# A change to a kernel

A Trainium2 kernel in Tile. Each change is traced through the code before it is run; then its result is given, and at the end why.

## The inputs

From the reference program:

~~~python
D_MODEL = 1024
BATCH = 1
SEQ = 1024
DEPTH = 2
DEC_BATCH = 8
DEC_SEQ = 8
PAST_LEN = 8192
PAGE_SIZE = 128
GLA_HEADS = 4
GLA_DK = D_MODEL // 2
GLA_DV = D_MODEL
GLA_DK_HEAD = GLA_DK // GLA_HEADS
GLA_DV_HEAD = GLA_DV // GLA_HEADS
GATE_RANK = 16
GATE_TAU = 16.0
GLA_CHUNK = 64
WINDOWS = (128, 512, 2048)
DILATIONS = (1, 4, 16)
N_GROUPS = 3
HEAD_DIM = 64
HEADS_PER_GROUP = D_MODEL // HEAD_DIM
KV_HEADS = 4
Q_PER_KV = HEADS_PER_GROUP // KV_HEADS
Q_BLOCK = 128
N_BUCKETS = 32
MAX_EXACT = 16
MAX_DISTANCE = 2048
D_FF = -(-8 * D_MODEL // (3 * 256)) * 256
EPS = 1e-6
kernel_name = 'yoco_gla_dilated_swa_decode_step'
_drawn_inputs = setup_inputs
def setup_inputs(seed: int = 0) -> dict:
    key = jax.random.key(seed)
    ks = jax.random.split(key, 20)
    n_a = DEPTH // 2
    n_b = DEPTH - n_a
    f32 = jnp.float32
    nrm = lambda k, shp, sc: jax.random.normal(k, shp, f32) * sc
    x_prompt = nrm(ks[0], (BATCH, SEQ, D_MODEL), 1.0)
    x_sample = nrm(ks[1], (DEC_BATCH, DEC_SEQ, D_MODEL), 1.0)
    state_gla = nrm(ks[2], (n_a, DEC_BATCH, GLA_HEADS, GLA_DK_HEAD, GLA_DV_HEAD), 0.5)
    cache_win1 = nrm(ks[3], (DEC_BATCH, min(WINDOWS[0], PAST_LEN), 2, KV_HEADS, HEAD_DIM), 1.0)
    cache_win2 = nrm(ks[4], (DEC_BATCH, min(WINDOWS[1], PAST_LEN), 2, KV_HEADS, HEAD_DIM), 1.0)
    cache_win3 = nrm(ks[5], (DEC_BATCH, min(WINDOWS[2], PAST_LEN), 2, KV_HEADS, HEAD_DIM), 1.0)
    norm_g = 1.0 + nrm(ks[6], (DEPTH, 4, D_MODEL), 0.02)
    w_in_a = nrm(ks[7], (n_a, D_MODEL, 2 * GLA_DK + 2 * GLA_DV + GATE_RANK), D_MODEL ** -0.5)
    w_a2 = nrm(ks[8], (n_a, GATE_RANK, GLA_DK), GATE_RANK ** -0.5)
    b_a = nrm(ks[9], (n_a, GLA_DK), 0.1)
    g_onorm = 1.0 + nrm(ks[10], (n_a, GLA_DV_HEAD), 0.02)
    w_o_a = nrm(ks[11], (n_a, GLA_DV, D_MODEL), GLA_DV ** -0.5)
    g_kv = 1.0 + nrm(ks[12], (D_MODEL,), 0.02)
    w_kv = nrm(ks[13], (D_MODEL, N_GROUPS * 2 * KV_HEADS * HEAD_DIM), D_MODEL ** -0.5)
    w_q_b = nrm(ks[14], (n_b, D_MODEL, N_GROUPS * HEADS_PER_GROUP * HEAD_DIM), D_MODEL ** -0.5)
    w_o_b = nrm(ks[15], (n_b, HEADS_PER_GROUP * HEAD_DIM, D_MODEL), (HEADS_PER_GROUP * HEAD_DIM) ** -0.5)
    rel_bias = nrm(ks[16], (N_BUCKETS, N_GROUPS * HEADS_PER_GROUP), 0.1)
    w_gate_up = nrm(ks[17], (DEPTH, D_MODEL, 2 * D_FF), D_MODEL ** -0.5)
    w_down = nrm(ks[18], (DEPTH, D_FF, D_MODEL), D_FF ** -0.5)
    return {'x_prompt': x_prompt, 'x_sample': x_sample, 'state_gla': state_gla,
            'cache_win1': cache_win1, 'cache_win2': cache_win2, 'cache_win3': cache_win3,
            'norm_g': norm_g, 'w_in_a': w_in_a, 'w_a2': w_a2, 'b_a': b_a, 'g_onorm': g_onorm,
            'w_o_a': w_o_a, 'g_kv': g_kv, 'w_kv': w_kv, 'w_q_b': w_q_b, 'w_o_b': w_o_b,
            'rel_bias': rel_bias, 'w_gate_up': w_gate_up, 'w_down': w_down}
def setup_inputs(seed=0):
    import zlib
    import numpy as np
    out = dict(_drawn_inputs(seed))
    spreads = {}
    factors = {'g_kv': 2.885}
    for name, (base, spread) in spreads.items():
        noise = np.random.default_rng([zlib.crc32(name.encode()), seed]).standard_normal(out[name].shape)
        drawn = base * np.exp(spread * noise) if base else spread * noise
        out[name] = __import__('jax').numpy.asarray(drawn.astype(out[name].dtype))
    for name, factor in factors.items():
        out[name] = (out[name] * factor).astype(out[name].dtype)
    return out
~~~

## The kernel

This version passes the check below. Parts that the changes do not touch are left out, as marked.

~~~python
from contextlib import ExitStack
import concourse.bass as bass
import concourse.tile as tile
from concourse import mybir
from concourse._compat import with_exitstack
F32 = mybir.dt.float32
F32R = mybir.dt.float32r
U8 = mybir.dt.uint8
AF = mybir.ActivationFunctionType
ALU = mybir.AluOpType
P = 128
D = 1024
KD = 8
SEQ = 1024
NB = 8
NS = 8
TOK = SEQ + NB * NS
EPS = 1e-6
CH = [(0, 384), (384, 384), (768, 320)]
TT = [[0, 128, 256], [0, 128, 256], [0, 128, 192]]
DFF = 2816
NHC = DFF // P
QSCALE = 128 ** -0.5
LEVELS = [64, 32, 16, 8, 4, 2, 1]
DIL = [1, 4, 16]
# ... lines 26 to 31 stand in the diff
        self.k, self.ahead = k, ahead
        self.plan, self.made, self.at = [], [], 0
    def add(self, src, shape, gain=None, cols=None):
        self.plan.append((src, shape, gain, cols))
        return len(self.plan) - 1
    def _make(self):
        k, nc = self.k, self.k.nc
        src, (a, b), gain, cols = self.plan[len(self.made)]
        n = len(self.made)
        st = k.base.tile([P, D], F32, name=f"ws{n}", tag="ws", bufs=k.nws)
        h = k.base.tile([P, D], F32R, name=f"wh{n}", tag="wh", bufs=k.nw)
        l = k.base.tile([P, D], F32R, name=f"wl{n}", tag="wl", bufs=k.nw)
        v = [t.rearrange("p (a b) -> p a b", b=b) for t in (st, h, l)]
        w = b if cols is None else cols
        with k.tc.high_priority():
            load = nc.sync.dma_start(out=v[0][:, :, :w], in_=src)
            if k.shifts and any(k.u_u[l][3] <= n < k.u_d[l][NHC - 4] for l in range(2)):
                with k.tc.issue_after(load.ins):
                    nc.sync.dma_start(out=k.shifts[0][0], in_=k.shifts[0][1])
                k.shifts.pop(0)
            if cols is not None:
# ... lines 53 to 55 left out
            if gain is None:
# ... lines 57 to 65 left out
        self.made.append((v[1], v[2]))
    def get(self, n):
        while len(self.made) <= min(n + self.ahead, len(self.plan) - 1):
            self._make()
        return self.made[n]
class Kern:
    def __init__(self, ctx, tc, ins, outs, dbg):
        self.ctx, self.tc, self.nc = ctx, tc, tc.nc
# ... lines 74 to 79 stand in the diff
        return f"{s}_{self.n}"
    def ps(self, tag):
        if tag == "mm" and self.three:
            self.turn = (self.turn + 1) % 3
            tag = "mx" if self.turn == 2 else "mm"
        if tag in ("pp", "po"):
            self.turn += 1
            tag = {"pp": "nrm", "po": "mx"}[tag] if self.turn % 2 or not self.free else "mm"
        return self.psum.tile([P, 512], F32, name=self.nm(tag), tag=tag, bufs={"mm": 2, "mx": 1, "aux": 4, "nrm": 1}[tag])
    def U(self, c):
        n = CH[c][1]
        t = "U" if n == 384 else "U2"
        return self.base.tile([P, n], F32R, name=self.nm("u"), tag=t, bufs=32 if n == 384 else 16)
    def Y(self, c, full=False):
        n = 384 if full else CH[c][1]
        t = "Y" if n == 384 else "Y2"
        return self.pool.tile([P, n], F32, name=self.nm("y"), tag=t, bufs=self.bufs[t])
    def T(self, dt=F32):
        return self.pool.tile([P, 384], dt, name=self.nm("t"), tag="T", bufs=self.bufs["T"])
    def H(self, dt=F32):
        return self.pool.tile([P, 384], dt, name=self.nm("h"), tag="H", bufs=self.bufs["H"])
    def small(self, w=4):
        return self.base.tile([P, 8], F32, name=self.nm("s"), tag="small", bufs=12)[:, :w]
# ... lines 103 to 115 stand in the diff
        nt = CH[c][1]
        w = self.W.get(unit)
        for k in range(KD):
            self.mm3(ps[:, :nt], (w[0][:, k, n0:n0 + n], w[1][:, k, n0:n0 + n]),
                     (u[k][c][0][:, :nt], u[k][c][1][:, :nt]), k == 0, k == KD - 1)
    def squares(self, sqs, src, n, k, own=None):
        nc = self.nc
        t = own or self.T()
        nc.scalar.activation(t[:, :n], src, AF.Square)
        if k % 2:
            nc.vector.tensor_add(sqs[-1][:, :n], sqs[-1][:, :n], t[:, :n])
        else:
            sqs.append(t)
    def rstd_col(self, acc, c, width, p):
        nc = self.nc
        accs = acc if isinstance(acc, list) else [acc]
        for x, a in enumerate(accs):
            for j, t0 in enumerate(TT[c]):
                nc.tensor.matmul(p[:, 384 + j:385 + j], lhsT=a[:, t0:t0 + P], rhs=self.ones,
# ... lines 135 to 139 left out
    def rstd(self, acc, c, width):
        p = self.ps("nrm")
        r = self.rstd_col(acc, c, width, p)
        for j, t0 in enumerate(TT[c]):
            self.nc.tensor.transpose(p[:, t0:t0 + P], r[:, j:j + 1].to_broadcast([P, P]), self.ident)
        return p
    def split_u(self, src, c):
        nc, n = self.nc, CH[c][1]
        h, l = self.U(c), self.U(c)
        nc.scalar.activation(h, src[:, :n], AF.Copy)
        nc.vector.tensor_sub(l, src[:, :n], h.bitcast(F32))
        return h, l
    def prenorm(self, u, hs, acc, c, g):
        nc, n = self.nc, CH[c][1]
        rb = self.rstd(acc, c, D)
        for k in range(KD):
            t = self.T()
            if g is None:
                nc.vector.tensor_mul(t[:, :n], hs[k][:, :n], rb[:, :n])
            else:
                nc.vector.scalar_tensor_tensor(
                    out=t[:, :n], in0=hs[k][:, :n], scalar=self.gain(g, k), in1=rb[:, :n],
# ... lines 162 to 165 left out
    def residual(self, c):
        hs = []
# ... lines 168 to 186 left out
    def setup(self):
        nc, tc, ctx = self.nc, self.tc, self.ctx
        self.base = ctx.enter_context(tc.tile_pool(name="base", bufs=1))
        self.psum = ctx.enter_context(tc.tile_pool(name="psum", bufs=1, space=bass.MemoryType.PSUM))
        b = self.base
        self.ident = b.tile([P, P], F32, name="ident")
# ... lines 193 to 218 left out
        def col(src, n0, n=P):
            return W.add(src[:, n0:n0 + n].rearrange("(k p) n -> p k n", p=P), (KD, P), cols=None if n == P else n)
        def col4(src, k0, n0, gain=None):
            return W.add(src[k0 * P:(k0 + 4) * P, n0:n0 + 256].rearrange("(k p) n -> p k n", p=P), (4, 256), gain)
        def col2(src, k0, n0, gain=None):
            return W.add(src[k0 * P:(k0 + 2) * P, n0:n0 + 512].rearrange("(k p) n -> p k n", p=P), (2, 512), gain)
        def row(src, k):
# ... lines 226 to 244 left out
    def ffn_units(self, l, col, row):
# ... lines 246 to 249 left out
        for m in range(NHC // 2):
# ... lines 251 to 253 left out
            for c in (2 * m, 2 * m + 1):
                self.u_d[l][c] = row(dn, c)
    def params(self):
        nc = self.nc
        for x in range(2):
            lm = self.H()
            nc.scalar.dma_start(out=lm, in_=self.i["c_lmask"][:, x * 384:(x + 1) * 384])
            nc.vector.tensor_copy(self.lmask[:, 3 * x:3 * x + 3].rearrange("p l i -> p (l i)"), lm)
        st = self.H()
        nc.scalar.dma_start(out=st[0:64, :P], in_=self.i["norm_g"].rearrange("l f (k p) -> (l f k) p", p=P))
        nc.scalar.dma_start(out=st[64:72, :P], in_=self.i["g_kv"].rearrange("(k p) -> k p", p=P))
        nc.scalar.dma_start(out=st[72:76, :P], in_=self.i["b_a"].rearrange("o (k p) -> (o k) p", p=P))
        nc.scalar.dma_start(out=st[76:78, :P], in_=self.i["g_onorm"].rearrange("o (k p) -> (o k) p", p=P))
        self.wa2 = [self.H(), self.H()]
# ... lines 268 to 270 left out
        pt = self.ps("aux")
        nc.tensor.transpose(pt[:, :78], st[0:78, :P], self.ident[0:78, 0:78])
        nc.scalar.activation(self.gains, pt[:, :78], AF.Copy)
    def bias_rows(self):
        nc = self.nc
        rb = self.H()
        nc.scalar.dma_start(out=rb[0:32, :48], in_=self.i["rel_bias"])
        nc.vector.memset(rb[32:33, :48], NEG)
        for x in range(6):
            g = x % 3
            oh = self.H()
# ... lines 282 to 284 left out
            t = self.H()
            nc.scalar.activation(t[0:16], pb[0:16, :384], AF.Copy)
            nc.scalar.dma_start(out=self.ext[x], in_=t[0:16])
    def cache_shifts(self):
        res = []
        for g, parts in ((2, 8), (1, 2), (0, 1)):
            n = (WIN[g] - NS) // parts
            for b in range(NB):
                to = self.o[7 + g][b].rearrange("w k c d -> w (k c d)")
                src = self.i[f"cache_win{g + 1}"][b].rearrange("w k c d -> w (k c d)")
                res += [(to[x * n:(x + 1) * n], src[NS + x * n:NS + (x + 1) * n]) for x in range(parts)]
        return res
    def load_x(self, c):
        nc, n = self.nc, CH[c][1]
        t0 = CH[c][0]
        xs = []
        for j in range(3):
            pieces = []
            for q in range(3):
                t = self.H()
                w = 384 if q < 2 else 256
                if c == 2 and j == 2:
                    src = self.i["x_sample"].rearrange("b s d -> (b s) d")[:, q * 384:q * 384 + w]
                    nc.sync.dma_start(out=t[0:64, :w], in_=src)
                else:
                    nc.sync.dma_start(out=t[:, :w], in_=self.i["x_prompt"][0, t0 + j * P:t0 + (j + 1) * P, q * 384:q * 384 + w])
                pieces.append(t)
            xs.append(pieces)
        hs, acc = [], []
        for k in range(KD):
            pt = self.ps("aux")
            for j in range(3):
                m = 64 if (c == 2 and j == 2) else P
                nc.tensor.transpose(pt[:, j * P:j * P + m], xs[j][k // 3][0:m, (k % 3) * P:(k % 3) * P + P],
                                    self.ident[0:m, 0:m])
            h = self.Y(c)
            if k % 2:
                nc.vector.tensor_copy(h[:, :n], pt[:, :n])
            else:
                nc.scalar.activation(h[:, :n], pt[:, :n], AF.Copy)
            self.squares(acc, pt[:, :n], n, k)
            nc.sync.dma_start(out=self.hT[c][k], in_=h[:, :n])
            hs.append(h)
        return hs, acc
    def evac(self, ps, c, scale=None):
        nc, n = self.nc, CH[c][1]
        t = self.Y(c)
        with self.tc.high_priority():
            nc.scalar.activation(t[:, :n], ps[:, :n], AF.Copy, scale=1.0 if scale is None else scale)
        return t
    def proj_v(self, u, h, c):
        nc, n = self.nc, CH[c][1]
        vs = [self.Y(c, full=True) for _ in range(2)]
        wv = [self.W.get(x) for x in self.u_v[h]]
        for j, t0 in enumerate(TT[c]):
            ps = self.ps("mm")
            for k in range(KD):
                w = wv[k // 4]
                self.mm3(ps[:, :256], (u[k][c][0][:, t0:t0 + P], u[k][c][1][:, t0:t0 + P]),
# ... lines 344 to 348 left out
    def gates(self, h, c):
        nc, n = self.nc, CH[c][1]
# ... lines 351 to 355 left out
        nc.scalar.activation(t[:, :n], pz[:, :n], AF.Abs, bias=ba)
        nc.vector.tensor_scalar(m[:, :n], pz[:, :n], ba, 0.0, ALU.add, ALU.min)
        nc.scalar.activation(t[:, :n], t[:, :n], AF.Exp, scale=-1.0)
        nc.scalar.activation(t[:, :n], t[:, :n], AF.Ln, bias=1.0)
# ... lines 360 to 365 left out
    def gla(self, h, c, q, k, b, vs, S):
        nc, n = self.nc, CH[c][1]
        sample = c == 2
        npr = 256 if sample else 384
        nt = npr // P
        mm = nc.tensor.matmul
# ... lines 372 to 386 left out
        for li, s in enumerate(LEVELS):
# ... lines 388 to 391 left out
            fv, bv, qv, kv = vw(f), vw(b), vw(q), vw(k)
# ... lines 393 to 412 left out
        qt, kt = self.H(), self.H()
# ... lines 414 to 416 left out
        last = b[:, :npr].rearrange("p (j i) -> p j i", i=P)[:, :, P - 1:P]
# ... lines 418 to 429 left out
        for j, t0 in enumerate(TT[c]):
# ... lines 431 to 434 left out
        ch = [[], []]
        for j in range(nt):
# ... lines 437 to 451 left out
            S = Sn
        if sample:
            nc.sync.dma_start(out=self.o[2][0, 0, h], in_=S)
            for bb in range(NB):
                Sb = self.H()
                nc.scalar.dma_start(out=Sb[:, :256], in_=self.i["state_gla"][0, bb, h])
                for f in range(2):
                    self.mmc(ch[f], po[f][:, s0 + bb * NS:s0 + (bb + 1) * NS], lhsT=Sb[:, f * P:(f + 1) * P],
# ... lines 460 to 463 left out
                for f in range(2):
                    mm(pS[:, f * P:(f + 1) * P], lhsT=km[64:128, :P], rhs=vs[f][64:128, 256:384], start=True, stop=True)
# ... lines 466 to 468 left out
            for f in range(2):
                self.mmc(ch[f], po[f][:, s0:s1], lhsT=vs[f][64:128, 256:384], rhs=att[64:128, s0:s1], start=False, stop=True)
        acc = self.T()
        nc.scalar.activation(acc[:, :n], po[0][:, :n], AF.Square)
        t = self.T()
        nc.scalar.activation(t[:, :n], po[1][:, :n], AF.Square)
        nc.vector.tensor_add(acc[:, :n], acc[:, :n], t[:, :n])
        rp = self.rstd(acc, c, 256)
# ... lines 477 to 483 left out
        return S
    def proj_a(self, u, c):
        n = CH[c][1]
        ps = self.ps("mm")
        self.gemm(ps, self.u_a, u, c, 0)
        self.nc.scalar.activation(self.aT[32 * c:32 * c + 16, :n], ps[0:16, :n], AF.Copy)
    def proj_qkv(self, u, h, c):
        ps = self.ps("mm")
        self.gemm(ps, self.u_q[h], u, c, 0)
        q = self.evac(ps, c, QSCALE)
        ps = self.ps("mm")
# ... lines 495 to 497 left out
    def proj_r(self, u, c):
        for m in range(8):
            ps = self.ps("mm")
            self.gemm(ps, self.u_r[m], u, c, 0)
            t = self.evac(ps, c)
            self.nc.sync.dma_start(out=self.rT[c][m], in_=t[:, :CH[c][1]])
    def layer0(self):
        u = [[None] * 3 for _ in range(KD)]
        self.params()
        self.aT = self.H()
        steps = [(h, c) for h in range(4) for c in range(3)]
        made = []
        for c in range(3):
            hs, acc = self.load_x(c)
            self.prenorm(u, hs, acc, c, 0)
            self.proj_a(u, c)
            made.append(self.proj_qkv(u, 0, c))
        S = None
        for s, (h, c) in enumerate(steps):
            q, k, vs = made[s]
            if s == 11:
                self.first = self.out_prep(0, 0)
            b = self.gates(h, c)
            S = self.gla(h, c, q, k, b, vs, S if c else None)
            if s + 3 < len(steps):
                made.append(self.proj_qkv(u, *steps[s + 3]))
# ... lines 524 to 528 left out
    def out_prep(self, l, c):
        nc, n = self.nc, CH[c][1]
        u = [[None] * 3 for _ in range(KD)]
        for k in range(KD):
            if l == 0:
                t = self.T()
            else:
                if k % 2 == 0:
                    x = self.wslot("wl" if k % 4 else "wh")
# ... lines 538 to 546 left out
    def out_gemm(self, l, u, c):
        nc, n = self.nc, CH[c][1]
        ys, acc = [], self.H()
        for m in range(8):
            ps = self.ps("mm")
            self.gemm(ps, self.u_o[l][m], u, c, 0)
            y = self.evac(ps, c)
            t = self.T() if m else acc
            nc.scalar.activation(t[:, :n], y[:, :n], AF.Square)
            if m:
                nc.vector.tensor_add(acc[:, :n], acc[:, :n], t[:, :n])
            ys.append(y)
        return ys, acc
    def out_norm(self, ys, acc, u2, c, g_post, g_pre, rows):
        nc = self.nc
        hs = self.residual(c)
        acc = self.postnorm(ys, acc, c, g_post, hs, not rows)
        self.prenorm(u2, hs, acc, c, g_pre)
        if rows:
            for j, t0 in enumerate(TT[c]):
                for k0 in range(0, KD, 3):
                    w = min(3, KD - k0) * P
                    pt = self.ps("nrm")
# ... lines 570 to 607 left out
        ws = [self.W.get(self.u_d[l][2 * p + e]) for e in range(2)]
        for m in range(8):
            ps = self.ps("mm")
# ... lines 611 to 654 left out
    def finish_norm(self, c, ys, g_post, u2, g_pre):
        nc, n = self.nc, CH[c][1]
        acc = []
        for k in range(KD):
            self.squares(acc, ys[k][:, :n], n, k)
        hs = self.residual(c)
        acc = self.postnorm(ys, acc, c, g_post, hs, True)
        self.prenorm(u2, hs, acc, c, g_pre)
    def kv_group(self, u, g, cs):
        nc = self.nc
        for c in cs:
            for j, t0 in enumerate(TT[c]):
                smp = c == 2 and j == 2
                ps = self.ps("mm")
                for k in range(KD):
                    w = self.W.get(self.u_kv[g][k // 2])
                    self.mm3(ps, (u[k][c][0][:, t0:t0 + P], u[k][c][1][:, t0:t0 + P]),
                             (w[0][:, k % 2], w[1][:, k % 2]), k == 0, k == KD - 1)
                tok = CH[c][0] + t0
                r = slice(64, 128) if smp else slice(0, P)
                for e in range(2):
                    t = self.T()
                    es = slice(e * 256, (e + 1) * 256)
                    with self.tc.high_priority():
                        if e:
                            nc.vector.tensor_copy(t[r, :256], ps[r, es])
                        else:
                            nc.scalar.activation(t[r, :256], ps[r, es], AF.Copy)
                    if smp:
                        nc.sync.dma_start(out=self.kvn[g][:, es], in_=t[r, :256])
                        continue
                    nc.sync.dma_start(out=self.kvs[g][tok:tok + P, es], in_=t[:, :256])
                    w0 = SEQ - min(WIN[g], SEQ)
                    if tok >= w0:
                        nc.scalar.dma_start(out=self.o[3 + g][0, tok - w0:tok - w0 + P, e].rearrange("t c d -> t (c d)"),
                                            in_=t[:, :256])
        if 2 in cs:
            nc.gpsimd.dma_start(out=self.o[7 + g][:, WIN[g] - NS:].rearrange("b i k c d -> b i (k c d)"),
# ... lines 693 to 702 stand in the diff
                for k in range(KD):
                    w = wq[k // 4]
# ... lines 705 to 710 stand in the diff
                    if n1 < n:
# ... lines 712 to 718 stand in the diff
        for t, off in ((kr[:, :, 0], 0), (kr[:, :, 1], 0), (v, 256)):
            src = self.kvs[g][:, off + c * 64:off + (c + 1) * 64]
            if g == 0:
                nc.sync.dma_start(out=t, in_=src.rearrange("(t p) d -> p t d", p=P))
            elif g == 1:
                tv = t.rearrange("p (r h) d -> p r h d", h=2)
                sv = src.rearrange("(h p r) d -> p h r d", p=P, r=4)
                for h in range(2):
                    nc.sync.dma_start(out=tv[:, :, h], in_=sv[:, h])
            else:
                nc.sync.dma_start(out=t, in_=src.rearrange("(m t) d -> m t d", t=8))
        bias = self.tl("bias", [P, 4, 256 if g < 2 else P])
        ext = self.ext[3 + g]
        nc.sync.dma_start(out=bias, in_=bass.AP(tensor=ext.tensor, offset=ext.offset + 4 * c * 384,
                                                ap=[[1, P], [384, 4], [1, 256 if g < 2 else P]]))
        kT = self.tl("KT", [P, SEQ])
        for hf in range(2):
            pt = self.ps("pp")
            for t in range(4):
                nc.tensor.transpose(pt[:, t * P:(t + 1) * P],
                                    kr[:, hf * 4 + t].rearrange("p e d -> p (e d)"), self.ident)
            if hf:
                nc.vector.tensor_copy(kT[:, 512:], pt)
            else:
                nc.scalar.activation(kT[:, :512], pt, AF.Copy)
        return kT, v, bias
    def attend(self, c, g, q, kT, v, bias):
        nc = self.nc
        mm = nc.tensor.matmul
        og = self.og[g][c]
        for t in range(8):
            if g == 0:
                qv = [x[:, t * P:(t + 1) * P] for x in q]
                first = max(t - 1, 0)
                nk = 2 if t else 1
                dst = og[t * P:(t + 1) * P]
            elif g == 1:
                r, h = t // 2, t % 2
                qv = [x[:, h * 512:(h + 1) * 512].rearrange("p (m r) -> p r m", r=4)[:, r] for x in q]
                first, nk = r * 2, 1 + h
                dst = og[h * 512:(h + 1) * 512].rearrange("(m r) n -> r m n", r=4)[r]
            else:
                qv = [x[:, :SEQ].rearrange("p (m r) -> p r m", r=8)[:, t] for x in q]
                first, nk = t, 1
                dst = og.rearrange("(m r) n -> r m n", r=8)[t]
            w = nk * P
            row = self.tl("row", [P, 264])
            pr = []
            ps = [self.ps("aux") for _ in range(2)]
# ... lines 768 to 775 stand in the diff
                nc.vector.tensor_tensor_reduce(s[:, :w], pv, bias[:, hq, :w][:, ::-1], -1.0, 1e38,
                                               ALU.add, ALU.min, row[:, 256 + hq:257 + hq])
# ... lines 778 to 794 stand in the diff
                for kt in range(nk):
                    self.mmc(ch, po[:, hq * 64:(hq + 1) * 64], lhsT=pT[kt][:, hq * P:(hq + 1) * P],
# ... lines 797 to 803 stand in the diff
            m = self.wslot("wl" if i % 2 else "wh")[:, :792].rearrange("p (g n) -> p g n", g=3)
            for g in range(3):
                nc.sync.dma_start(out=m[:, g], in_=self.og[g][c][i * P:(i + 1) * P])
            nm, ls = m[:, :, 256:260], m[:, :, 260:264]
            mn = self.small(4)
            nc.vector.tensor_tensor(out=mn, in0=nm[:, 0], in1=nm[:, 1], op=ALU.min)
            nc.vector.tensor_tensor(out=mn, in0=mn, in1=nm[:, 2], op=ALU.min)
            ex = self.tl("st", [P, 3, 4])
            wl = self.tl("st", [P, 3, 4])
            nc.vector.tensor_sub(ex, mn.unsqueeze(1).to_broadcast([P, 3, 4]), nm)
            nc.scalar.activation(ex, ex, AF.Exp)
            nc.vector.tensor_mul(wl, ex, ls)
            sl = self.small(4)
            nc.vector.tensor_add(sl, wl[:, 0], wl[:, 1])
            nc.vector.tensor_add(sl, sl, wl[:, 2])
            nc.vector.reciprocal(sl, sl)
            nc.vector.tensor_mul(ex, ex, sl.unsqueeze(1).to_broadcast([P, 3, 4]))
            for g in range(3):
                ov = m[:, g, :256].rearrange("p (h d) -> p h d", d=64)
                nc.vector.tensor_mul(ov, ov, ex[:, g].unsqueeze(2).to_broadcast([P, 4, 64]))
            nc.vector.tensor_add(m[:, 0, :256], m[:, 0, :256], m[:, 1, :256])
            nc.vector.tensor_add(m[:, 0, :256], m[:, 0, :256], m[:, 2, :256])
            pt = self.ps("po")
            for e in range(2):
                nc.tensor.transpose(pt[:, e * P:(e + 1) * P], m[:, 0, e * P:(e + 1) * P], self.ident)
            t = self.tl("MT", [P, 256])
            nc.scalar.activation(t, pt[:, :256], AF.Copy)
            for e in range(2):
                nc.sync.dma_start(out=self.oT[i // 3][2 * c + e][:, (i % 3) * P:(i % 3 + 1) * P], in_=t[:, e * P:(e + 1) * P])
            yield
    def wslot(self, tag):
        return self.base.tile([P, D], F32, name=self.nm("x"), tag=tag, bufs=self.nw)
    def sample_bias(self, sb, g):
        nc = self.nc
        nc.vector.memset(sb[:, P:P + 2 * NS], NEG)
        dma = nc.gpsimd.dma_start
        for p in range(2):
            ext = self.ext[g][p * 8:(p + 1) * 8]
            for i in range(NS):
                r = slice(p * 64 + i * 8, p * 64 + (i + 1) * 8)
                sh = (i, i // 4, 0)[g]
                n0 = P + p * NS
                dma(out=sb[r, 0:P], in_=ext[:, 127 - sh:255 - sh])
                if g == 0:
                    dma(out=sb[r, n0:n0 + NS], in_=ext[:, 255 - i:263 - i])
                    continue
                dma(out=sb[r, n0 + i:n0 + i + 1], in_=ext[:, 255:256])
                if g == 1 and i >= 4:
                    dma(out=sb[r, n0 + i - 4:n0 + i - 3], in_=ext[:, 254:255])
    def sample_setup(self, g):
        nc = self.nc
        qd, x, st = self.wslot("wh"), self.wslot("wl"), self.wslot("wh")
        nc.gpsimd.memset(qd, 0.0)
        for cc in range(2):
            es = slice(cc * 64, (cc + 1) * 64)
            for p in range(2):
                nc.sync.dma_start(out=st[es, p * 256:(p + 1) * 256].rearrange("d (h t) -> d h t", h=4),
                                  in_=self.qs[g][2 * p + cc].rearrange("h d t -> d h t"))
                sv = st[es, p * 256:(p + 1) * 256].rearrange("d (h b t) -> d b t h", h=4, b=NB)
                dv = qd[es].rearrange("d (b p t c h) -> d b p t c h", b=NB, p=2, c=2, h=4)
                for b in range(NB):
                    nc.gpsimd.tensor_copy(dv[:, b, p, :, cc], sv[:, b])
        kn, sb = x[:, :P], x[:, P:P + P + 2 * NS]
        nc.sync.dma_start(out=st[0:64, 512:768], in_=self.kvn[g][:, 0:256])
        pk = self.ps("pp")
        for p in range(2):
            nc.tensor.transpose(pk[:, p * 64:(p + 1) * 64], st[0:64, 512 + p * P:512 + (p + 1) * P], self.ident[0:64, 0:64])
        nc.scalar.activation(kn, pk[:, :P], AF.Copy)
        self.sample_bias(sb, g)
        return qd, kn, sb
    def sample(self, g, b, qd, kn, sb):
        nc = self.nc
        mm = nc.tensor.matmul
        n = CLASSES[g]
        step = WIN[g] // P
        def fetch(kv):
            cw = self.i[f"cache_win{g + 1}"][b, :, kv].rearrange("(m r) c d -> m r (c d)", r=step)
            res = []
            for x in range(0, n, 4):
                w = min(4, n - x)
                t = self.wslot("wl" if x else "wh")
                nc.sync.dma_start(out=t[:, :w * 256].rearrange("m (r n) -> m r n", r=w), in_=cw[:, x:x + w])
                res.append(t)
            return res
        def cls(ts, r, p):
            return ts[r // 4][:, (r % 4) * 256 + p * P:(r % 4) * 256 + (p + 1) * P]
        def cols(t, r):
            if g == 0:
                return t
            if g == 2:
                return t[:, r * 8:(r + 1) * 8]
            return t.rearrange("k (e r x) -> k r e x", e=2, r=4)[:, r]
        def half(t, p):
            return t[:, p * 64:(p + 1) * 64]
        ks = fetch(0)
        yield
        vs = fetch(1)
        sc = self.wslot("wl")
        st, s, pT, pTn, o, vn = (sc[:, 0:128], sc[:, 128:272], sc[:, 272:400], sc[0:16, 400:528], sc[:, 528:656], sc[0:16, 656:912])
        for p in range(2):
            nc.sync.dma_start(out=vn[p * NS:(p + 1) * NS], in_=self.kvn[g][b * NS:(b + 1) * NS, 256:512])
        kts = []
        for x, src in enumerate(ks):
            t = self.wslot("wl" if x else "wh")
            w = min(1024, n * 256)
            for x0 in range(0, w, 512):
                xw = min(512, w)
                pk = self.ps("pp")
                for y in range(0, xw, P):
                    nc.tensor.transpose(pk[:, y:y + P], src[:, x0 + y:x0 + y + P], self.ident)
                if x0:
                    nc.vector.tensor_copy(t[:, x0:x0 + xw], pk[:, :xw])
                else:
                    nc.scalar.activation(t[:, x0:x0 + xw], pk[:, :xw], AF.Copy)
                yield
            kts.append(t)
        qb = qd[:, b * P:(b + 1) * P]
        pst = self.ps("aux")
# ... lines 922 to 927 stand in the diff
        nc.tensor.transpose(ps[:, :P], st, self.ident)
        mm(ps[:, P:P + 2 * NS], lhsT=qb, rhs=kn.rearrange("d (p t) -> d p t", p=2)[:, :, b * NS:(b + 1) * NS], start=True, stop=True)
        nm, l = self.sml[:, g, 0, b:b + 1], self.sml[:, g, 1, b:b + 1]
        nc.vector.tensor_tensor_reduce(s, ps[:, :P + 2 * NS], sb, -1.0, 1e38, ALU.add, ALU.min, nm)
        nc.scalar.activation(s, s, AF.Exp, bias=nm, scale=-1.0, accum_out=l)
        yield
        pp = self.ps("pp")
        nc.tensor.transpose(pp[:, :P], s[:, :P], self.ident)
        nc.tensor.transpose(pp[0:2 * NS, P:2 * P], s[:, P:], self.ident)
        nc.scalar.activation(pT, pp[:, :P], AF.Copy)
        nc.vector.tensor_copy(pTn, pp[0:2 * NS, P:2 * P])
        yield
        po = self.ps("po")
        ch = []
# ... lines 942 to 947 stand in the diff
        nc.sync.dma_start(out=self.os[g][:, b * P:(b + 1) * P], in_=o)
        yield
    def sample_merge(self):
        nc = self.nc
        o = [self.wslot("wh" if g else "wl") for g in range(3)]
# ... lines 953 to 955 left out
        x = self.wslot("wl")
        mn, sl = x[:, 0:NB], x[:, NB:2 * NB]
        ex = x[:, 16:16 + 3 * NB].rearrange("p (g b) -> p g b", g=3)
        wl = x[:, 64:64 + 3 * NB].rearrange("p (g b) -> p g b", g=3)
        nc.vector.tensor_tensor(out=mn, in0=nm[:, 0], in1=nm[:, 1], op=ALU.min)
        nc.vector.tensor_tensor(out=mn, in0=mn, in1=nm[:, 2], op=ALU.min)
        nc.vector.tensor_sub(ex, mn.unsqueeze(1).to_broadcast([P, 3, NB]), nm)
        nc.scalar.activation(ex, ex, AF.Exp)
        nc.vector.tensor_mul(wl, ex, ls)
        nc.vector.tensor_add(sl, wl[:, 0], wl[:, 1])
        nc.vector.tensor_add(sl, sl, wl[:, 2])
        nc.vector.reciprocal(sl, sl)
        nc.vector.tensor_mul(ex, ex, sl.unsqueeze(1).to_broadcast([P, 3, NB]))
        for g in range(3):
            for hf in range(2):
                pf = self.ps("aux")
                for b in range(4):
                    nc.tensor.transpose(pf[:, b * P:(b + 1) * P], ex[:, g, hf * 4 + b:hf * 4 + b + 1].to_broadcast([P, P]),
                                        self.ident)
                hs = slice(hf * 512, (hf + 1) * 512)
                nc.vector.tensor_mul(o[g][:, hs], o[g][:, hs], pf)
                if g:
                    nc.vector.tensor_add(o[0][:, hs], o[0][:, hs], o[g][:, hs])
        so = self.wslot("wl")
        ov = o[0].rearrange("d (b p t c h) -> d p c h b t", b=NB, p=2, c=2, h=4)
        for p in range(2):
            for cc in range(2):
                for h in range(4):
                    k, e = 4 * p + 2 * cc + h // 2, h % 2
                    nc.vector.tensor_copy(
                        so[e * 64:(e + 1) * 64, k * 64:(k + 1) * 64].rearrange("d (b t) -> d b t", b=NB),
# ... lines 987 to 989 left out
    def finish_out(self, c, ys):
        nc, n = self.nc, CH[c][1]
        xs = []
        for j in range(3):
            x = self.wslot("wl" if j % 2 else "wh")
            nc.sync.dma_start(out=x, in_=self.hr[c][j])
            xs.append(x)
        acc = []
        for k in range(KD):
            self.squares(acc, ys[k][:, :n], n, k)
            nc.scalar.activation(ys[k][:, :n], ys[k][:, :n], AF.Copy, scale=self.gain(7, k))
        r = self.rstd_col(acc, c, D, self.ps("nrm"))
        for j, t0 in enumerate(TT[c]):
            x = xs[j]
            for hf in range(2):
                pt = self.ps("aux")
                for k in range(4):
                    nc.tensor.transpose(pt[:, k * P:(k + 1) * P], ys[hf * 4 + k][:, t0:t0 + P], self.ident)
                xv = x[:, hf * 512:(hf + 1) * 512]
                nc.vector.scalar_tensor_tensor(out=xv, in0=pt, scalar=r[:, j:j + 1], in1=xv, op0=ALU.mult, op1=ALU.add)
            if c == 2 and j == 2:
                nc.sync.dma_start(out=self.o[1].rearrange("b i n -> (b i) n"), in_=x[64:128])
            else:
                nc.sync.dma_start(out=self.o[0][0, CH[c][0] + t0:CH[c][0] + t0 + P], in_=x)
    def cross(self, u):
        seq = [(c, g) for g in ORDER for c in range(4)]
        side = []
# ... lines 1017 to 1043 stand in the diff
        tc = self.tc
        self.setup()
        with tc.tile_pool(name="p1", bufs=1) as self.pool:
            self.bufs = {"Y": 16, "Y2": 8, "H": 14, "T": 6}
            self.layer0()
            u = [[None] * 3 for _ in range(KD)]
            late = self.out_proj(0, u, 1, 2)
            u1 = [[None] * 3 for _ in range(KD)]
# ... lines 1052 to 1054 left out
            self.kv_group(u1, 0, [1])
            late()
            self.kv_group(u1, 1, [1])
            self.kv_group(u1, 0, [2])
            self.kv_group(u1, 1, [2])
            self.bias_rows()
            self.kv_group(u1, 2, [0, 1, 2])
        with tc.tile_pool(name="p3", bufs=1) as self.pool:
            self.bufs = {"Q": 4, "KT": 2, "K": 1, "V": 2, "bias": 2, "S": 8, "PT": 3, "row": 3, "MT": 2, "st": 6, "qn": 2}
            self.three = False
            self.cross(u1)
            self.three, self.free = True, False
        with tc.tile_pool(name="p4", bufs=1) as self.pool:
            self.bufs = {"Y": 16, "Y2": 8, "H": 14, "T": 6}
            late = self.out_proj(1, u, 5, 6)
            late = self.ffn(1, u, late, self.finish_out)
            late()
        assert not self.shifts
NAMES = ["x_prompt", "x_sample", "state_gla", "cache_win1", "cache_win2", "cache_win3", "norm_g", "w_in_a", "w_a2",
         "b_a", "g_onorm", "w_o_a", "g_kv", "w_kv", "w_q_b", "w_o_b", "rel_bias", "w_gate_up", "w_down"]
def constants():
# ... lines 1076 to 1081 left out
    for g, step in enumerate((1, 4, 16, 1, 4, 8)):
        for x in range(384):
            d = 255 - x if g < 3 else x - 127
            if 0 <= d <= 128 and (g < 5 or d % 2 == 0):
                d *= step
# ... lines 1087 to 1091 left out
    c["c_mask8"] = ((np.arange(P)[:, None] - 64) // NS == np.arange(NB)[None, :]).astype(np.float32)
    return c
@with_exitstack
def yoco_step_kernel(ctx, tc, ins, outs, dbg=None):
    k = Kern(ctx, tc, ins, outs, dbg)
# ... lines 1097 to 1102 left out
def kernel(**inputs):
# ... lines 1104 to 1106 left out
    from concourse import mybir as _mybir
    from concourse.bass_utils import run_bass_kernel_spmd as _run
    nc = _bacc.Bacc("TRN2", target_bir_lowering=False, num_devices=1)
    arrays, ins, outs = {}, {}, []
    host = {name: _np.ascontiguousarray(inputs[name]) for name in NAMES}
    host.update(constants())
    for name, a in host.items():
        arrays[f"in_{name}_dram"] = a
        ins[name] = nc.dram_tensor(f"in_{name}_dram", a.shape, _mybir.dt.from_np(a.dtype), kind="ExternalInput").ap()
    for i, (shape, dtype) in enumerate(_OUTS):
        dt = _mybir.dt.from_np(_np.dtype(dtype))
        outs.append(nc.dram_tensor(f"out_{i}_dram", shape, dt, kind="ExternalOutput").ap())
# ... lines 1119 to 1122 left out
~~~

## The check

Each version is built for the chip and then run in the instruction-level simulator with its race detector on. The run must end, and the outputs must be finite and agree with the reference within bounds. A version can fail by a data race, a semaphore race, a deadlock, NaN or inf, wrong values, a read of memory that it has not written, or a refusal by the build. The simulator fills memory that was never written with NaN and refuses most reads of bytes that still belong to an earlier tile. Tile gives a tile its slot at its first write; tiles of one tag take their slots in the order in which the code first writes them, while other ready work may be reordered; a deadlock over slots is found when the kernel is built.

## Change 1, to the kernel above

~~~diff
--- before.py
+++ after.py
@@ -26,6 +26,7 @@
 WIN = [128, 512, 2048]
 NEG = -1e30
 ORDER = [2, 1, 0]
+LEAD = 10
 CLASSES = [1, 4, 8]
 class Weights:
     def __init__(self, k, ahead=2):
@@ -74,6 +75,7 @@
         self.i, self.o, self.dbg = ins, outs, dbg
         self.nws, self.nw = 2, 8
         self.three, self.free, self.turn = True, False, 0
+        self.pace = None
         self.n = 0
     def nm(self, s):
         self.n += 1
@@ -103,13 +105,16 @@
     def mmc(self, chain, *args, **kw):
         m = self.nc.tensor.matmul(*args, **kw)
         if chain:
-            self.tc.add_manual_dep(
-                m.ins, chain[-1], mybir.DependencyInfo(mybir.DependencyClass.NoSync, mybir.DependencyReason.DATA),
-                reason="one accumulation at a time in a bank")
+            self.after(m, chain[-1])
         chain.append(m.ins.name)
+    def after(self, m, name):
+        self.tc.add_manual_dep(
+            m.ins, name, mybir.DependencyInfo(mybir.DependencyClass.NoSync, mybir.DependencyReason.DATA), reason="order")
     def mm3(self, out, w, x, start, stop):
         mm = self.nc.tensor.matmul
-        mm(out, lhsT=w[0], rhs=x[0], start=start, stop=False)
+        m = mm(out, lhsT=w[0], rhs=x[0], start=start, stop=False)
+        if self.pace and start is not None:
+            self.after(m, self.pace)
         mm(out, lhsT=w[0], rhs=x[1], start=False, stop=False)
         mm(out, lhsT=w[1], rhs=x[0], start=False, stop=stop)
     def gemm(self, ps, unit, u, c, n0, n=P, kk=None):
@@ -693,10 +698,10 @@
                                 in_=self.kvn[g].rearrange("(b i) n -> b i n", i=NS))
     def tl(self, tag, shape, dt=F32):
         return self.pool.tile(shape, dt, name=self.nm(tag), tag=tag, bufs=self.bufs[tag])
-    def proj_cq(self, u, c, g):
+    def proj_cq(self, u, c, g, q):
         nc = self.nc
         wq = [self.W.get(x) for x in self.u_cq[c, g]]
-        q = [self.tl("Q", [P, SEQ]) for _ in range(2)]
+        q += [self.tl("Q", [P, SEQ]) for _ in range(2)]
         for j in range(2):
             for ch, (t0, n) in enumerate(CH):
                 ps = self.ps("mm")
@@ -705,6 +710,7 @@
                     js = slice(j * P, (j + 1) * P)
                     self.mm3(ps[:, :n], (w[0][:, k % 4, js], w[1][:, k % 4, js]),
                              (u[k][ch][0][:, :n], u[k][ch][1][:, :n]), k == 0, k == KD - 1)
+                    yield
                 n1 = min(n, SEQ - t0)
                 with self.tc.high_priority():
                     nc.scalar.activation(q[j][:, t0:t0 + n1], ps[:, :n1], AF.Copy, scale=0.125)
@@ -712,7 +718,6 @@
                         qn = self.tl("qn", [P, NB * NS])
                         nc.scalar.activation(qn, ps[:, n1:n], AF.Copy, scale=0.125)
             nc.sync.dma_start(out=self.qs[g][c][2 * j:2 * j + 2].rearrange("e d t -> (e d) t"), in_=qn)
-        return q
     def attend_load(self, c, g):
         nc = self.nc
         kr, v = self.tl("K", [P, 8, 2, 64]), self.tl("V", [P, 8, 64])
@@ -768,8 +773,8 @@
             for hp in range(2):
                 for e in range(2):
                     es = slice(e * 64, (e + 1) * 64)
-                    mm(ps[e][:, hp * 256:hp * 256 + w], lhsT=qv[hp][es], rhs=kT[es, first * P:first * P + w],
-                       start=True, stop=True)
+                    m = mm(ps[e][:, hp * 256:hp * 256 + w], lhsT=qv[hp][es], rhs=kT[es, first * P:first * P + w],
+                           start=True, stop=True)
             for hq in range(4):
                 pv = ps[hq % 2][:, (hq // 2) * 256:(hq // 2) * 256 + w]
                 s = self.tl("S", [P, 256])
@@ -778,17 +783,19 @@
                 nc.scalar.activation(s[:, :w], s[:, :w], AF.Exp, bias=row[:, 256 + hq:257 + hq], scale=-1.0,
                                      accum_out=row[:, 260 + hq:261 + hq])
                 pr.append(s)
+            yield m.ins.name
             pT = []
             for kt in range(nk):
                 pp = self.ps("pp")
                 for hq in range(4):
-                    nc.tensor.transpose(pp[:, hq * P:(hq + 1) * P], pr[hq][:, kt * P:(kt + 1) * P], self.ident)
+                    m = nc.tensor.transpose(pp[:, hq * P:(hq + 1) * P], pr[hq][:, kt * P:(kt + 1) * P], self.ident)
                 x = self.tl("PT", [P, 512])
                 if (t + kt) % 2:
                     nc.vector.tensor_copy(x, pp)
                 else:
                     nc.scalar.activation(x, pp, AF.Copy)
                 pT.append(x)
+                yield m.ins.name
             po = self.ps("po")
             ch = []
             for hq in range(4):
@@ -797,7 +804,7 @@
                              rhs=v[:, first + kt], start=kt == 0, stop=kt == nk - 1)
             nc.scalar.activation(row[:, :256], po[:, :256], AF.Copy)
             nc.sync.dma_start(out=dst, in_=row)
-            yield
+            yield ch[-1]
     def merge(self, c):
         nc = self.nc
         for i in range(8):
@@ -922,6 +929,7 @@
         for r in range(n):
             for p in range(2):
                 mm(cols(half(pst, p), r), lhsT=cls(kts, r, p), rhs=cols(half(qb, p), r), start=True, stop=True)
+            yield
         nc.scalar.activation(st, pst[:, :P], AF.Copy)
         yield
         ps = self.ps("aux")
@@ -942,6 +950,8 @@
         for p in range(2):
             for r in range(n):
                 self.mmc(ch, cols(half(po, p), r), lhsT=cls(vs, r, p), rhs=cols(half(pT, p), r), start=not ch, stop=False)
+                if r % 2:
+                    yield
         for p in range(2):
             self.mmc(ch, half(po, p), lhsT=vn[:, p * P:(p + 1) * P], rhs=half(pTn, p), start=False, stop=p == 1)
         nc.scalar.activation(o, po[:, :P], AF.Copy)
@@ -1017,27 +1027,47 @@
         def samples(smp, g, bs):
             for b in bs:
                 yield from self.sample(g, b, *smp)
-        def advance():
+        def advance(last=False):
             for e in list(side):
-                for _ in range(e[1]):
+                e[2] += e[1]
+                while e[2] >= 1 or last:
+                    e[2] -= 1
                     if next(e[0], self) is self:
                         side.remove(e)
                         break
-        q = self.proj_cq(u, *seq[0])
+        marks = []
+        q = []
+        for _ in self.proj_cq(u, *seq[0], q):
+            pass
         for x, (c, g) in enumerate(seq):
             kvb = self.attend_load(c, g)
-            if x == len(seq) - 1:
+            end = x == len(seq) - 1
+            steps = 24 if g == 2 else 32
+            if end:
                 self.free = True
                 smp = self.sample_setup(g)
-                side += [[samples(smp, g, range(e, NB, 2)), 4] for e in range(2)]
-            for _ in self.attend(c, g, q, *kvb):
+                side += [[samples(smp, g, range(e, NB, 2)), 1.5, 0] for e in range(2)]
+            else:
+                qn = []
+                proj = [self.proj_cq(u, *seq[x + 1], qn), 48 / steps, 0]
+                side.insert(0, proj)
+            for m in self.attend(c, g, q, *kvb):
+                marks.append(m)
+                self.pace = marks[-LEAD] if len(marks) >= LEAD else None
                 advance()
-            if x + 1 < len(seq):
-                q = self.proj_cq(u, *seq[x + 1])
-            if c == 3 and x + 1 < len(seq):
-                side.append([samples(self.sample_setup(g), g, range(NB)), 3])
+            if not end:
+                if proj in side:
+                    for _ in proj[0]:
+                        pass
+                    side.remove(proj)
+                q = qn
+                if c == 3:
+                    side.append([samples(self.sample_setup(g), g, range(NB)), {2: 2.0, 1: 1.2}[g], 0])
             if g == ORDER[-1]:
-                side.append([self.merge(c), 2])
+                side.append([self.merge(c), 0.4, 0])
+        self.pace = None
+        for e in side:
+            e[1] = 1
         while side:
             advance()
     def run(self):
~~~

### Trace

1. The hunks in order.
   - `LEAD = 10` and `self.pace = None` are new Python state.
   - `mmc` now goes through a new `after`. `mm3` orders its first matmul behind `self.pace` when that is set.
   - `proj_cq` becomes a generator that fills a passed list. It yields after each `mm3` and holds its `wh`/`wl` weight tiles and an `mm` bank across yields.
   - `attend` yields TensorE instruction names, now three or four times per `t`.
   - `sample` gains yields while `pst` (tag `aux`) and `po` (tag `mx`) are open.
   - `cross` runs the next projection as a side generator with fractional rates, sets `pace`, and drains what is left.

2. Python control flow. `attend` yields `1 + nk + 1` per tile: g=2 gives 24, g=1 gives 16 + 12 = 28, g=0 gives 16 + 15 = 31. `proj_cq` yields 2·3·8 = 48 times. At g=2 the rate is 2, so 48 calls reach the last yield and the drain runs the final DMA. At g=1, 28·1.5 = 42 calls are made and six groups are drained. `if proj in side` guards the removal. `q = qn` therefore always holds two tiles. The `while` in `advance` ends because `last` is never passed and the counter drops. This closes.

3. Tag `Q`, bufs 4. Attend x reads two tiles while projection x+1 writes two. Tiles from x-1 are dead once its attend is done. The count is 4 of 4 and closes. `qn` has two slots and each tile is read by one DMA.

4. Accumulation with interleaving. Can another group clear the projection's bits? The Trainium skill's PSUM page says `first_mm` clears bits over one bank × quadrants. Each PSUM tile is `[P, 512]` F32, a whole bank. Attend, transposes and samples write other tiles, so no foreign start lands in the projection's bank. Within `po`, the `mmc` chain still orders the group. This closes.

5. `pst` open across yields. Tag `aux` has 4 slots. Two final samples hold two, and attend's pair makes four. Attend's pair is read by instructions emitted before its yield. This closes.

6. `po` open across yields for g=2 and g=1, tag `mx`, one slot. Attend's next `po` must wait for matmuls emitted later. Do those need attend's `po`? They read `vs`, `pT`, `pTn` and `vn`, all with slots already, and their evacuation writes `o` inside `sc`. Other ready work may be reordered, so the release can be reached. No cycle from this place alone.

7. `pace`. It is an edge from each first projection matmul to the attend mark ten back. Both are on TensorE, and the mark was emitted earlier. By itself it points backward. Its effect is that the end of projection x+1 cannot precede the attend x mark nine steps before the last.

8. Tags `wh`/`wl`, bufs `self.nw` = 8. How many are live now? `get(n)` makes units through `n + ahead`, default 2. `proj_cq` reads two units (`wq[k // 4]`). After `get` of both, its own two and the next two exist, each with one `wh` and one `wl`: four of each tag. `wq[0]` is last read at j=1, ch=2, k=3 and `wq[1]` at k=7, so neither dies before the projection's last group. Formerly that whole body was emitted together and waited for no side work, so a sample beside attend met only the two prefetched units. Now four stay live through attend.

9. First sample of g=2, beside attend x=4 (c=0, g=1, 28 steps). `sample_setup` leaves `qd` in `wh` and `x` (for `kn`, `sb`) in `wl` for all samples. The rate is 2.0 and the projection for x=5 is first in `side`.
   - Step 1: the projection calls `get`, so wl holds 4 weight tiles plus `x` = 5. The sample's first call does `fetch(0)`: one `wh`, one `wl`, making wl 6. Its second call does `fetch(1)`, wl 7, then `sc = self.wslot("wl")`, first written by the `vn` DMA, wl 8. `kts[0]` goes to `wh`: 4 + `qd` + `ks[0]` + `vs[0]` + `kts[0]` = 8, which fits.
   - Step 2: the second half of `kts[0]`, then `t = self.wslot("wl" if x else "wh")` with x=1. This is `kts[1]`, the ninth `wl`.

10. Can any of the eight go first? `ks[1]` still has columns 512 to 1023 to transpose. Those need another `ps("pp")` tile. With `free` False, `pp` is always `nrm`, one slot, and it holds the first half until that half is copied into `kts[1]`. `vs[1]` and `sc` are read or written after `kts`. `x` serves all eight samples. The next units' two `wl` tiles wait for projection x=6. Only the two tiles of projection x=5 remain.

11. Can projection x=5 finish while the copy into `kts[1]` is blocked? At step 28 its `pace` is the mark of step 19 of attend x=4, and the drained groups keep it. Attend reaches that mark only through `pp = self.ps("pp")` tiles in `nrm`, emitted after step 2. Tiles of one tag are first written in code order, so they stand behind the sample's pk. The mark at step 19 is t=5's score matmul, since pairs of t take 3 + 4 steps. The scores of t=5 need no `nrm` themselves. Does the chain still hold?

12. Correction to step 11's link: the scores go to `aux`, and their results go to `S`, bufs 8, four per t. Scores of t=0 and t=1 fill the eight `S` tiles. Tiles of t=2 need t=0's released by transposes into `nrm`. Step 2 is t=0's transpose, emitted before pk; t=1's transposes are after it. So t=2's `S` can be filled, but t=3's cannot. `aux` then holds t=3 and t=4 score banks unread, four slots. The pair for t=5 needs t=3's banks read, so the mark at step 19 is unreachable. The sample's own `aux` tile only adds pressure.

13. The cycle: copy to `kts[1]` waits for a `wl` slot; the slot waits for the last matmuls of projection x=5; they wait for the step 19 mark; that waits for `aux`, `S` and `nrm`; `nrm` waits for the copy. The former code had 2 + 1 + 4 = 7 `wl` tiles at this place, so no such wait arose. The call that creates `Weights` is in omitted lines; the printed default of `ahead` is 2.

14. Weighing: banks, Q slots, flags and the generator arithmetic hold. The ninth `wl` tile arises from printed counts and the `pace` edge shuts the only outlet, so slot allocation should stall at build, ahead of any value check. The residual doubt is an omitted override of `ahead` or `nw`. The forecast is a deadlock.

Verdict before the run: it deadlocks (chance of passing: 20 in 100).

### Result

The version deadlocked.

~~~text
DeadlockException: Deadlock detected!
Tile ws127_18456 (needed by I-18459, InstDMACopy from kernel.py::48) is waiting for a slot of tag 'ws' of pool 'base' (bufs=2); all of that tag's slots are held by ws125_17753, ws126_17765.
Tile nrm_2496_17106 (needed by I-17107, InstMatmult from kernel.py::920) is waiting for a slot of tag 'nrm' of pool 'psum' (bufs=1); all of that tag's slots are held by nrm_2494_17090.
Tile x_2493_17089 (needed by I-17095, InstActivation from kernel.py::924) is waiting for a slot of tag 'wl' of pool 'base' (bufs=8); all of that tag's slots are held by wl121_16471, wl122_16483, wl123_17024, wl124_17036, x_2464_16903, x_2484_17054, x_2486_17058, x_2487_17060.
Tile K_2747_18414 (needed by I-18416, InstDMACopy from kernel.py::732) is waiting for a slot of tag 'K' of pool 'p3' (bufs=1); all of that tag's slots are held by K_2613_17711.
Tile V_2748_18415 (needed by I-18420, InstDMACopy from kernel.py::732) is waiting for a slot of tag 'V' of pool 'p3' (bufs=2); all of that tag's slots are held by V_2468_16981, V_2614_17712.
Tile bias_2749_18422 (needed by I-18423, InstDMACopy from kernel.py::737) is waiting for a slot of tag 'bias' of pool 'p3' (bufs=2); all of that tag's slots are held by bias_2469_16988, bias_2615_17719.
If the tiles on a line above must be live at the same time, raise bufs= for their tag or give some of them another tag.
  line 1149, in kernel: with _tile.TileContext(nc) as tc:
~~~

## Trying a fix

Steps 9 to 13 found it: x_2493 is kts[1], and four weight tiles wl121 to wl124 plus x_2464, x_2484, x_2486 and x_2487 hold wl. The long-lived x_2464 needs only 272 columns, so moving it to its own p3 tag frees the missing slot.

~~~diff
--- before.py
+++ after.py
@@ -860,5 +860,6 @@
     def sample_setup(self, g):
         nc = self.nc
-        qd, x, st = self.wslot("wh"), self.wslot("wl"), self.wslot("wh")
+        qd, st = self.wslot("wh"), self.wslot("wh")
+        x = self.tl("kn", [P, 2 * P + 2 * NS])
         nc.gpsimd.memset(qd, 0.0)
         for cc in range(2):
@@ -1091,5 +1092,6 @@
             self.kv_group(u1, 2, [0, 1, 2])
         with tc.tile_pool(name="p3", bufs=1) as self.pool:
-            self.bufs = {"Q": 4, "KT": 2, "K": 1, "V": 2, "bias": 2, "S": 8, "PT": 3, "row": 3, "MT": 2, "st": 6, "qn": 2}
+            self.bufs = {"Q": 4, "KT": 2, "K": 1, "V": 2, "bias": 2, "S": 8, "PT": 3, "row": 3, "MT": 2, "st": 6, "qn": 2,
+                         "kn": 2}
             self.three = False
             self.cross(u1)
~~~

The wl peak becomes four weights, ks[1], vs[1], sc and kts[1]: eight of eight. Two kn slots cover the g=1 and g=0 overlap. They add 2176 bytes per partition; p3 reaches about 63600, below the 67072 of p1. The risks are wh, briefly oversubscribed by merge and by the paired final samples, and the sample's open mx bank. Both appear to drain through work that needs no blocked slot. Chance of passing: 79 in 100.

The patched version passed the check.

The run confirms that the build orders every instruction with `x` in its own `kn` tag, and that the outputs agree; the patched version was not run on a chip. The patch cures the fault and keeps the interleaving and the `pace` edges. It gives up 2176 bytes per partition. `wh` stays at eight of eight beside the g=2 samples, and `m` in `merge` also draws on it, so another long-lived `wh` tile is a risk.

## Why change 1 failed

The rule, as the check states it: a tile takes its slot at its first write, in code order within its tag. A full tag therefore stalls the build when the next release depends on work behind the tile that lacks a slot. Before the change, the whole body of the projection stood in the code ahead of the sample's tiles beside attend and waited for none of them, so its own weight tiles could always be released. The tiles that had to stay then took seven of the eight `wl` slots.

On a chip. The build stops while the instructions are being ordered, so no program exists and nothing reaches a chip.

The trace in hindsight. The forecast was right. Steps 8 to 10 decided it, together with the edge that step 7 describes.
Step 2: "six groups are drained" is false; six `mm3` calls remain, inside the last group of eight.
Step 11: "The mark at step 19 is t=5's score matmul" is false. The spans are 1-3, 4-7, 8-10, 11-14, 15-17, 18-21, so step 18 is the score and step 19 a transpose, needing `nrm` directly.
Step 12: "`aux` then holds t=3 and t=4 score banks" is false. The sample's `ps` is emitted at step 8, before t=3's scores at step 11, and waits for `st`, hence `kts[1]`. So "The sample's own `aux` tile only adds pressure" is false too: `pst` keeps a slot, and `ps` stands ahead of t=3's scores in the tag.
The doubt in steps 13 and 14 about `ahead` or `nw` is settled by wl121 to wl124 and bufs=8.

To carry over. When a block of work is spread beside other work, recount each shared tag with every tile that the block now keeps, prefetched ones included, live until its last read. Then check whether an added ordering edge makes the release of those tiles depend on work queued behind the tile that lacks a slot.
